# A change to a kernel

A Trainium2 kernel in Tile for eight cores. Each change is traced through the code before it is run; then its result is given, and at the end why.

## The inputs

From the reference program:

~~~python
D_MODEL = 1024
BATCH = 1
SEQ = 1024
DEPTH = 1
N_ATT_HEADS = 8
ATT_HEAD_DIM = 64
ATT_WIDTH = N_ATT_HEADS * ATT_HEAD_DIM
KV_LATENT = 128
IDX_HEADS = 4
IDX_DIM = 64
TOPK_MAX = 256
Q_BLOCK = 128
N_MLP_GROUPS = 8
MLP_GROUP_DIM = 64
MLP_WIDTH = N_MLP_GROUPS * MLP_GROUP_DIM
CHUNK = 128
MIX_WIDTH = ATT_WIDTH + MLP_WIDTH
D_FF = 2816
DEEPNORM_ALPHA = float((2 * DEPTH) ** 0.25)
DEEPNORM_BETA = float((8 * DEPTH) ** -0.25)
LN_EPS = 1e-5
IN_COLS = ATT_WIDTH + KV_LATENT + IDX_HEADS * IDX_DIM + IDX_DIM + IDX_HEADS + 2 * MLP_WIDTH
SPLITS = tuple(np.cumsum([ATT_WIDTH, KV_LATENT, IDX_HEADS * IDX_DIM, IDX_DIM, IDX_HEADS]).tolist())
kernel_name = "hybrid_dsa_gmlp_macaron_deepnorm"
_first_inputs = setup_float32
_narrow_inputs = setup_float32
~~~

The reference program's inputs, by name, type and shape, before any split over the cores:

~~~text
x: bfloat16 [1, 1024, 1024]
ffn1_w1: bfloat16 [1, 1024, 2816]
ffn1_w3: bfloat16 [1, 1024, 2816]
ffn1_w2: bfloat16 [1, 2816, 1024]
ln1_g: bfloat16 [1, 1024]
ln1_b: bfloat16 [1, 1024]
w_in: bfloat16 [1, 1024, 1988]
kv_norm_g: bfloat16 [1, 128]
w_uk: bfloat16 [1, 8, 128, 64]
w_uv: bfloat16 [1, 8, 128, 64]
gmlp_ln_g: bfloat16 [1, 512]
gmlp_ln_b: bfloat16 [1, 512]
gmlp_ws: bfloat16 [1, 8, 128, 128]
gmlp_bs: bfloat16 [1, 8, 128]
w_out: bfloat16 [1, 1024, 1024]
ln2_g: bfloat16 [1, 1024]
ln2_b: bfloat16 [1, 1024]
ffn2_w1: bfloat16 [1, 1024, 2816]
ffn2_w3: bfloat16 [1, 1024, 2816]
ffn2_w2: bfloat16 [1, 2816, 1024]
ln3_g: bfloat16 [1, 1024]
ln3_b: bfloat16 [1, 1024]
~~~

## The kernel

This version passes the check below.

~~~python
import numpy as np
from concourse import mybir
import concourse.bass as bass
from concourse.libnrt import PhysicalAddress, get_dma_mask_from_physical, logical_to_physical_core_id
F32 = mybir.dt.float32
F16 = mybir.dt.float16
BF = mybir.dt.bfloat16
A = mybir.AluOpType
AF = mybir.ActivationFunctionType
POOL = mybir.EngineType.Pool
GROUP = [list(range(8))]
ALPHA = 2.0 ** 0.25
EPS = 1e-5
NIT = 12
BIG = 16384.0
TIE = 2.0 ** -12
S1 = 16.0
S2 = 64.0
SM = 16.0 * ALPHA
def input_shard_spec():
    return {
        "x": (None, ("core_a", "core_b"), None),
        "ffn1_w1": (None, None, "hbm"),
        "ffn1_w3": (None, None, "hbm"),
        "ffn1_w2": (None, "hbm", None),
    }
def kernel(tc, ins, outs):
    nc = tc.nc
    V, S, G, PE, SP = nc.vector, nc.scalar, nc.gpsimd, nc.tensor, nc.sync
    x = ins["x"][0]
    from contextlib import ExitStack
    with ExitStack() as es:
        C = es.enter_context(tc.sbuf_pool(name="const", bufs=1))
        W = es.enter_context(tc.sbuf_pool(name="wts", bufs=11))
        B = es.enter_context(tc.sbuf_pool(name="work", bufs=1))
        R2 = es.enter_context(tc.sbuf_pool(name="rot", bufs=2))
        P1 = es.enter_context(tc.psum_pool(name="one", bufs=4))
        P2 = es.enter_context(tc.psum_pool(name="two", bufs=2))
        def one(dt=F32, shape=(128, 512)):
            return P1.tile(list(shape), dt, name="one", tag="one")
        def two():
            return P2.tile([128, 1024], F32, name="two", tag="two")
        def chunk():
            return W.tile([128, 4096], BF, name="wchunk", tag="wchunk")
        def after(inst, dep):
            tc.add_manual_dep(inst.ins, dep.ins.name, mybir.DependencyInfo(mybir.DependencyClass.Sync, mybir.DependencyReason.DATA),
                              reason="keep the exchange's DMA window clear")
        rbuf = [C.tile([128, 512], F32, name="rbuf%d" % i) for i in range(2)]
        ki_all = C.tile([128, 8, 128], F16, name="ki_all")
        c_all = C.tile([128, 8, 256], F16, name="c_all")
        OUT = ((0, 256), (256, 384), (640, 384))
        yP = [C.tile([128, 8, n], BF, name="yP%d" % a) for a, n in OUT]
        cc = es.enter_context(tc.collective(
            replica_groups=GROUP,
            shared_outs=[rbuf[0][:], rbuf[1][:], ki_all[:], c_all[:]] + [y[:] for y in yP], sems=7))
        es.enter_context(tc.manual_schedule())
        xin = B.tile([128, 2048], BF, name="xin", tag="u")
        for i in range(2):
            SP.dma_start(out=xin[:, i * 1024:(i + 1) * 1024], in_=x[i * 128:(i + 1) * 128, :])
        w1v = ins["ffn1_w1"][0].rearrange("(k p) f -> p k f", p=128)
        w3v = ins["ffn1_w3"][0].rearrange("(k p) f -> p k f", p=128)
        w2v = ins["ffn1_w2"][0].rearrange("(t p) d -> p t d", p=128)
        NF1 = 11
        w1c, w3c, w2c = [], [], []
        for c0 in range(0, NF1, 4):
            n = min(4, NF1 - c0)
            t1, t3 = chunk(), chunk()
            v1 = t1[:].rearrange("p (k f) -> p k f", k=8)
            v3 = t3[:].rearrange("p (k f) -> p k f", k=8)
            step = 2 if c0 == 0 else n
            for s in range(0, n, step):
                m = min(step, n - s)
                a, b = (c0 + s) * 128, (c0 + s + m) * 128
                SP.dma_start(out=v1[:, :, s * 128:(s + m) * 128], in_=w1v[:, :, a:b])
                SP.dma_start(out=v3[:, :, s * 128:(s + m) * 128], in_=w3v[:, :, a:b])
            w1c.append(v1)
            w3c.append(v3)
        lnb = {}
        for nm in ("ln1_b", "ln2_b"):
            lnb[nm] = C.tile([8, 128], BF, name="rows_" + nm)
            SP.dma_start(out=lnb[nm][:], in_=ins[nm][0].rearrange("(k p) -> k p", p=128))
        wuk_n = C.tile([128, 8, 64], BF, name="wuk_n")
        SP.dma_start(out=wuk_n[:], in_=ins["w_uk"][0].rearrange("h c d -> c h d"))
        ws_n = C.tile([128, 8, 128], BF, name="ws_n")
        SP.dma_start(out=ws_n[:], in_=ins["gmlp_ws"][0].rearrange("g t s -> t g s"))
        for c0 in range(0, NF1, 4):
            n = min(4, NF1 - c0)
            t = chunk()
            v = t[:].rearrange("p (t d) -> p t d", t=4)
            SP.dma_start(out=v[:, 0:n, :], in_=w2v[:, c0:c0 + n, :])
            w2c.append(v)
        def bc_tile(nm, n):
            t = C.tile([128, n], BF, name="bc_" + nm, tag="bc_" + nm.replace("ln3", "ln1"))
            i = SP.dma_start(out=t[:], in_=ins[nm].broadcast_to([128, n]))
            return t, i
        win = ins["w_in"][0].rearrange("(k p) f -> p k f", p=128)
        def load_win(a, b):
            t = chunk()
            v = t[:].rearrange("p (k f) -> p k f", k=8)
            return v, SP.dma_start(out=v[:, :, 0:b - a], in_=win[:, :, a:b])
        wI, _ = load_win(512, 964)
        kvg, _ = bc_tile("kv_norm_g", 128)
        ones_h = C.tile([128, 128], F16, name="ones_h")
        idh = C.tile([128, 128], F16, name="idh")
        idb = C.tile([128, 128], BF, name="idb")
        G.memset(ones_h[:], 1.0)
        G.affine_select(out=idh[:], in_=ones_h[:], pattern=[[-1, 128]], base=0, channel_multiplier=1,
                        compare_op=A.is_equal, fill=0.0)
        V.tensor_copy(idb[:], idh[:])
        gpid = G.partition_id()
        tab = nc.inline_tensor(np.arange(1024, dtype=np.float32).reshape(1024, 1), name="qpos_table")
        qpos = C.tile([128, 1], F32, name="qpos")
        G.dma_start(out=qpos[:], in_=tab[bass.ds(gpid * 128, 128), :])
        jj = B.tile([128, 1024], F32, name="jj", tag="t4a")
        G.iota(jj[:], pattern=[[1, 1024]], base=0, channel_multiplier=0, allow_small_or_imprecise_dtypes=True)
        bsel = C.tile([8, 512], BF, name="bsel")
        G.memset(bsel[:], 1.0)
        G.affine_select(out=bsel[:], in_=bsel[:], pattern=[[1, 512]], base=0, channel_multiplier=-64,
                        compare_op=A.is_ge, fill=0.0)
        G.affine_select(out=bsel[:], in_=bsel[:], pattern=[[-1, 512]], base=63, channel_multiplier=64,
                        compare_op=A.is_ge, fill=0.0)
        rsel = C.tile([8, 1024], BF, name="rsel")
        G.memset(rsel[:], 1.0)
        G.affine_select(out=rsel[:], in_=rsel[:], pattern=[[1, 1024]], base=0, channel_multiplier=-128,
                        compare_op=A.is_ge, fill=0.0)
        G.affine_select(out=rsel[:], in_=rsel[:], pattern=[[-1, 1024]], base=127, channel_multiplier=128,
                        compare_op=A.is_ge, fill=0.0)
        idr = C.tile([128, 128], F16, name="idr")
        V.tensor_scalar(out=idr[:], in0=idh[:], scalar1=ALPHA / SM, scalar2=None, op0=A.mult)
        mhalf = C.tile([128, 1], F32, name="mhalf")
        V.memset(mhalf[:], -0.5)
        dum = C.tile([128, 1], F32, name="dum")
        zb = C.tile([128, 512], BF, name="zb")
        V.memset(zb[:], 0.0)
        def warm(n, rhs=None):
            d = one()
            for _ in range(n):
                PE.matmul(d[:], lhsT=idb[:], rhs=zb[:] if rhs is None else rhs, start=True, stop=True)
        warm(4)
        S.activation(out=dum[:], in_=mhalf[:], func=AF.Silu)
        xT = yP[0][:].rearrange("p a b -> p (a b)").rearrange("p (a b) -> p a b", a=8)
        for i in range(2):
            for hf in range(2):
                pt = one(BF, (128, 1024))
                for j in range(4):
                    k = hf * 4 + j
                    PE.transpose(pt[:, j * 128:(j + 1) * 128], xin[:, i * 1024 + k * 128:i * 1024 + (k + 1) * 128], idb[:])
                src = pt[:, 0:512].rearrange("p (k t) -> p k t", k=4)
                dst = xT[:, hf * 4:hf * 4 + 4, i * 128:(i + 1) * 128]
                if hf == 0:
                    S.activation(out=dst, in_=src, func=AF.Copy)
                else:
                    V.tensor_copy(dst, src)
        cm = C.tile([128, 1024], F16, name="cm")
        def mask_tables():
            cmx = B.tile([128, 1024], F32, name="cmx", tag="t4b")
            V.tensor_scalar(out=cmx[:], in0=jj[:], scalar1=qpos[:], scalar2=-40000.0, op0=A.is_gt, op1=A.mult)
            V.scalar_tensor_tensor(out=cm[:], in0=jj[:], scalar=-TIE, in1=cmx[:], op0=A.mult, op1=A.add)
        ta = B.tile([128, NIT, 3], F32, name="ta")
        tb = B.tile([128, NIT + 1, 3], F32, name="tb")
        tw = B.tile([128, NIT, 2], F32, name="tw")
        z3 = B.tile([128, 3], F32, name="z3")
        zm = B.tile([128, 3], F32, name="zm")
        zw = B.tile([128, 3], F32, name="zw")
        V.memset(ta[:], 1e9)
        V.memset(z3[:], 1e9)
        LO, HI, ZW = -BIG - 64.0, BIG + 64.0, 1024 * TIE
        for j, v in enumerate((-ZW / 2 - LO / 2, HI / 2 + ZW / 2, LO / 2)):
            V.memset(zm[:, j:j + 1], v)
        for j, v in enumerate((ZW + LO, HI - ZW, -LO)):
            V.memset(zw[:, j:j + 1], v)
        for i in range(NIT):
            V.memset(tw[:, i, 0:1], 2.0 ** -(i + 1))
            V.memset(tw[:, i, 1:2], -2.0 ** -(i + 1) if i == NIT - 1 else -2.0 ** -(i + 2))
        vpar = V.partition_id() % 2
        hT = yP[2][:].bitcast(F16).rearrange("p a b -> p (a b)")[:, 0:NF1 * 256].rearrange("p (a b) -> p a b", a=NF1)
        for f0 in range(0, NF1, 2):
            n = min(2, NF1 - f0)
            pa, pb = one(), one()
            for wc, ps in ((w1c, pa), (w3c, pb)):
                for j in range(n):
                    f = f0 + j
                    for k in range(8):
                        PE.matmul(ps[:, j * 256:(j + 1) * 256],
                                  lhsT=wc[f // 4][:, k, (f % 4) * 128:(f % 4 + 1) * 128],
                                  rhs=xT[:, k, :], start=(k == 0), stop=(k == 7))
            sl = R2.tile([128, 512], F32, name="silu", tag="p")
            w = n * 256
            S.activation(out=sl[:, :w], in_=pa[:, :w], func=AF.Silu)
            pv3, sv3 = (t[:, :w].rearrange("p (f t) -> p f t", f=n) for t in (pb, sl))
            for i in range(2):
                slot = (vpar if i == 0 else 1 - vpar) * 128
                V.scalar_tensor_tensor(out=hT[:, f0:f0 + n, bass.ds(slot, 128)], in0=pv3[:, :, i * 128:(i + 1) * 128],
                                       scalar=1.0 / S1, in1=sv3[:, :, i * 128:(i + 1) * 128], op0=A.mult, op1=A.mult)
            if f0 == 6:
                mask_tables()
        wukT = C.tile([128, 4, 128], BF, name="wukT")
        pt = one(BF, (128, 1024))
        for j in range(4):
            PE.transpose(pt[:, j * 128:(j + 1) * 128], wuk_n[:, 2 * j:2 * j + 2, :].rearrange("p a d -> p (a d)"), idb[:])
        V.tensor_copy(wukT[:].rearrange("p a b -> p (a b)"), pt[:, 0:512])
        G.affine_select(out=ws_n[:], in_=ws_n[:], pattern=[[0, 8], [-1, 128]], base=0, channel_multiplier=1,
                        compare_op=A.is_ge, fill=0.0)
        wsT = C.tile([128, 8, 128], BF, name="wsT")
        pt = one(BF, (128, 1024))
        for j in range(8):
            PE.transpose(pt[:, j * 128:(j + 1) * 128], ws_n[:, j, :], idb[:])
        V.tensor_copy(wsT[:].rearrange("p a b -> p (a b)"), pt[:])
        PIECES = ((0, 512), (512, 320), (832, 192))
        def ffn_half(y, piece, hv, wcs, nf):
            a, n = piece
            for f in range(nf):
                PE.matmul(y[:, 0:n], lhsT=hv(f),
                          rhs=wcs[f // 4][:, f % 4, a:a + n],
                          start=(f == 0), stop=(f == nf - 1))
        wki2 = C.tile([128, 8, 128], BF, name="wki2")
        for i in range(2):
            V.tensor_copy(wki2[:, :, i * 64:(i + 1) * 64], wI[:, :, 384:448])
        ysend = [B.tile([128, 512], F32, name="ysend%d" % i, tag=("t4a", "sc")[i]) for i in range(2)]
        xr = B.tile([128, 1024], F32, name="xr", tag="t4b")
        for n in range(2):
            yo = one()
            ffn_half(yo, (n * 512, 512), lambda f: hT[:, f, 128:256], w2c, NF1)
            gate0 = S.activation(out=ysend[n][:], in_=yo[:], func=AF.Copy, scale=S1 / (2 * ALPHA))
            if n == 0:
                g1, d = bc_tile("ln1_g", 1024)
                after(d, gate0)
                b1, _ = bc_tile("ln1_b", 1024)
            for arm in tc.SwitchCoreId([POOL], n=128):
                pe = PhysicalAddress.from_phys(arm.pa.phys ^ 1)
                cc.remote_dma(rbuf[n][:], ysend[n][:], remote_sem=cc.sems[5 + n], pid=pe.pnc, routing_id=pe.rid,
                              dma_engine_mask=get_dma_mask_from_physical(arm.pa.phys, pe.phys))
            cc.wait_inc(cc.sems[5 + n], 16, acquire=[rbuf[n][:]])
            V.tensor_tensor(out=xr[:, n * 512:(n + 1) * 512], in0=xin[:, bass.ds(vpar * 1024 + n * 512, 512)],
                                    in1=rbuf[n][:], op=A.add)
        wQ, d = load_win(0, 512)
        after(d, gate0)
        wZ1, _ = load_win(1476, 1988)
        bs_n = C.tile([8, 128], BF, name="bs_n")
        SP.dma_start(out=bs_n[:], in_=ins["gmlp_bs"][0])
        def residual_stats(ps, scale, res, name, pieces):
            u = B.tile([128, 1024], F32, name="u", tag="u")
            st = B.tile([128, len(ps), 6], F32, name="st_" + name)
            for i, (a, n) in enumerate(pieces):
                sl = slice(a, a + n)
                V.scalar_tensor_tensor(out=u[:, sl], in0=ps[i][:, 0:n], scalar=scale, in1=res[:, sl], op0=A.mult, op1=A.add)
                V.bn_stats(out=st[:, i, :], in_=u[:, sl])
            return u, st
        def moments(st, eps, name):
            mv = B.tile([128, 2], F32, name="mv_" + name)
            V.bn_aggr(out=mv[:], in_=st[:].rearrange("p a b -> p (a b)"))
            ve = B.tile([128, 1], F32, name="ve_" + name)
            V.tensor_scalar(out=ve[:], in0=mv[:, 1:2], scalar1=eps, scalar2=None, op0=A.add)
            rs = B.tile([128, 1], F32, name="rs_" + name)
            G.tensor_tensor(out=rs[:], in0=ve[:], in1=mhalf[:], op=A.pow)
            return mv, rs
        def shifts(rows):
            pts = []
            for hf in range(2):
                pt = one()
                PE.matmul(pt[:], lhsT=rows[:], rhs=rsel[:, hf * 512:(hf + 1) * 512], start=True, stop=False)
                pts.append(pt)
            return pts
        def norm_T(halves, mv, rs, g, pts):
            vs, res = [], []
            for i in range(2):
                v = B.tile([128, 512], F16, name="xn%d" % i, tag="xn%d" % i)
                V.scalar_tensor_tensor(out=v[:], in0=halves[i], scalar=mv[:, 0:1], in1=g[:, i * 512:(i + 1) * 512],
                                       op0=A.subtract, op1=A.mult)
                vs.append(v)
            dgr = B.tile([128, 128], F16, name="dgr", tag="dgr")
            S.activation(out=dgr[:], in_=idh[:], func=AF.Copy, scale=rs[:])
            for hf in range(2):
                pt = pts[hf]
                xt = B.tile([128, 4, 128], F16, name="xnT%d" % hf, tag="xnT%d" % hf)
                for j in range(4):
                    PE.matmul(pt[:, j * 128:(j + 1) * 128], lhsT=vs[hf][:, j * 128:(j + 1) * 128], rhs=dgr[:],
                              start=False, stop=(j == 3))
                if hf == 0:
                    S.activation(out=xt[:].rearrange("p a b -> p (a b)"), in_=pt[:], func=AF.Copy)
                else:
                    V.tensor_copy(xt[:].rearrange("p a b -> p (a b)"), pt[:])
                res.append(xt)
            return vs, lambda k: res[k // 4][:, k % 4, :]
        yw = [one() for _ in PIECES]
        for n, pc in enumerate(PIECES):
            ffn_half(yw[n], pc, lambda f: hT[:, f, 0:128], w2c, NF1)
        pts = shifts(lnb["ln1_b"])
        warm(4)
        u1, st1 = residual_stats(yw, S1 / (2 * ALPHA), xr, "l1", PIECES)
        mv1, rs1 = moments(st1, EPS / ALPHA ** 2, "l1")
        xn1, x1T = norm_T([u1[:, 0:512], u1[:, 512:1024]], mv1, rs1, g1, pts)
        pk = one()
        for k in range(8):
            PE.matmul(pk[:, 0:128], lhsT=wki2[:, k, :], rhs=x1T(k), start=(k == 0), stop=(k == 7))
        kib = B.tile([128, 128], F16, name="kib")
        S.activation(out=kib[:], in_=pk[:, 0:128], func=AF.Copy)
        inc = cc.remote_dma_broadcast_einops(ki_all[:], kib[:], remote_sem=cc.sems[0], repeat="R p f -> S p R f")
        cc.wait_inc(cc.sems[0], inc, acquire=[ki_all[:]])
        pc = one()
        for k in range(8):
            PE.matmul(pc[:, 0:128], lhsT=x1T(k), rhs=wI[:, k, 0:128], start=(k == 0), stop=(k == 7))
        for k in range(8):
            PE.matmul(pc[:, 128:132], lhsT=x1T(k), rhs=wI[:, k, 448:452], start=(k == 0), stop=(k == 7))
        sq = B.tile([128, 128], F32, name="sq")
        ssq = B.tile([128, 1], F32, name="ssq")
        S.activation(out=sq[:], in_=pc[:, 0:128], func=AF.Square, accum_out=ssq[:])
        msq = B.tile([128, 1], F32, name="msq")
        V.tensor_scalar(out=msq[:], in0=ssq[:], scalar1=1.0 / 128, scalar2=EPS, op0=A.mult, op1=A.add)
        crs = B.tile([128, 1], F32, name="crs")
        G.tensor_tensor(out=crs[:], in0=msq[:], in1=mhalf[:], op=A.pow)
        wis = B.tile([128, 4], F32, name="wis")
        V.tensor_scalar(out=wis[:], in0=pc[:, 128:132], scalar1=0.5 / 8.0, scalar2=None, op0=A.mult)
        dg = B.tile([128, 4, 128], F16, name="dg")
        cb = B.tile([128, 256], F16, name="cb")
        V.scalar_tensor_tensor(out=cb[:, 0:128], in0=pc[:, 0:128], scalar=crs[:], in1=kvg[:], op0=A.mult, op1=A.mult)
        pq = one()
        for j in range(2):
            for k in range(8):
                PE.matmul(pq[:, j * 128:(j + 1) * 128], lhsT=wI[:, k, 128 + j * 128:256 + j * 128], rhs=x1T(k),
                          start=(k == 0), stop=(k == 7))
        acc2 = [two(), two()]
        acc = [t[:, 0:512] for t in acc2]
        def fill(n):
            for _ in range(n):
                PE.matmul(acc2[0][:, 512:1024], lhsT=idb[:], rhs=zb[:], start=True, stop=True)
        pqq = acc2[1][:, 512:1024]
        def q_part(js):
            for j in js:
                for k in range(8):
                    PE.matmul(pqq[:, j * 128:(j + 1) * 128], lhsT=wQ[:, k, j * 128:(j + 1) * 128], rhs=x1T(k),
                              start=(k == 0), stop=(k == 7))
        q_part((0,))
        pt = one(F16, (128, 1024))
        PE.transpose(pt[:, 0:128], cb[:, 0:128], idh[:])
        V.tensor_copy(cb[:, 128:256], pt[:, 0:128])
        inc = cc.remote_dma_broadcast_einops(c_all[:], cb[:], remote_sem=cc.sems[1], repeat="R p f -> S p R f")
        cc.wait_inc(cc.sems[1], inc, acquire=[c_all[:]])
        for h in range(4):
            gate3 = V.tensor_scalar(out=dg[:, h, :], in0=idh[:], scalar1=wis[:, h:h + 1], scalar2=None, op0=A.mult)
        wZ0, d = load_win(964, 1476)
        after(d, gate3)
        qiT = B.tile([128, 2, 128], F16, name="qiT")
        S.activation(out=qiT[:].rearrange("p a b -> p (a b)"), in_=pq[:, 0:256], func=AF.Copy)
        S.activation(out=dum[:], in_=mhalf[:], func=AF.Gelu_apprx_tanh)
        qT = B.tile([128, 4, 128], F16, name="qT")
        rl = [R2.tile([128, 1024], F16, name="rl%d" % h, tag=("p", "ms")[h % 2]) for h in range(4)]
        def logits(h, n):
            lo = 64 * (h % 2)
            lg = one()
            PE.matmul(lg[:], lhsT=qiT[lo:lo + 64, h // 2, :], rhs=ki_all[lo:lo + 64, 4 * n:4 * n + 4, :],
                      start=True, stop=True)
            if n == 0:
                S.activation(out=rl[h][:, 0:512], in_=lg[:], func=AF.Relu)
            else:
                V.tensor_scalar(out=rl[h][:, 512:1024], in0=lg[:], scalar1=0.0, scalar2=None, op0=A.max)
        def weigh(h):
            for n in (1, 0):
                i = PE.matmul(acc[n], lhsT=dg[:, h, :], rhs=rl[h][:, n * 512:(n + 1) * 512],
                              start=(h == 0), stop=(h == 3))
            return i
        fill(3)
        for h, n in ((0, 0), (1, 1), (0, 1), (1, 0)):
            logits(h, n)
        for n in range(2):
            logits(2, n)
        weigh(0)
        for n in (1, 0):
            logits(3, n)
        for h in range(1, 4):
            gate2 = weigh(h)
        glg, d = bc_tile("gmlp_ln_g", 512)
        after(d, gate2)
        glb, _ = bc_tile("gmlp_ln_b", 512)
        wuv = C.tile([128, 8, 64], BF, name="wuv")
        SP.dma_start(out=wuv[:], in_=ins["w_uv"][0].rearrange("h c d -> c h d"))
        wo_v = ins["w_out"][0].rearrange("(t p) d -> p t d", p=128)
        woc = []
        for i in range(2):
            t = chunk()
            v = t[:].rearrange("p (t d) -> p t d", t=4)
            SP.dma_start(out=v[:], in_=wo_v[:, 4 * i:4 * i + 4, :])
            woc.append(v)
        g2, _ = bc_tile("ln2_g", 1024)
        b2, _ = bc_tile("ln2_b", 1024)
        NF2 = 22
        w1v = ins["ffn2_w1"][0].rearrange("(k p) f -> p k f", p=128)
        w3v = ins["ffn2_w3"][0].rearrange("(k p) f -> p k f", p=128)
        w2v = ins["ffn2_w2"][0].rearrange("(t p) d -> p t d", p=128)
        f1c, f3c, f2c = [], [], []
        for c0 in range(0, NF2, 4):
            n = min(4, NF2 - c0)
            for wv, lst in ((w1v, f1c), (w3v, f3c)):
                t = chunk()
                v = t[:].rearrange("p (k f) -> p k f", k=8)
                SP.dma_start(out=v[:, :, 0:n * 128], in_=wv[:, :, c0 * 128:(c0 + n) * 128])
                lst.append(v)
        for c0 in range(0, NF2, 4):
            n = min(4, NF2 - c0)
            t = chunk()
            v = t[:].rearrange("p (t d) -> p t d", t=4)
            SP.dma_start(out=v[:, 0:n, :], in_=w2v[:, c0:c0 + n, :])
            f2c.append(v)
        g3, _ = bc_tile("ln3_g", 1024)
        b3, _ = bc_tile("ln3_b", 1024)
        ax1 = B.tile([128, 1024], F32, name="ax1", tag="t4b")
        ax16 = B.tile([128, 1024], F16, name="ax16", tag="u")
        def residual2():
            for i in range(2):
                sl = slice(i * 512, (i + 1) * 512)
                S.activation(out=ax1[:, sl], in_=xn1[i][:], func=AF.Copy, scale=rs1[:])
                G.tensor_tensor(out=ax1[:, sl], in0=ax1[:, sl], in1=b1[:, sl], op=A.add)
        am2 = B.tile([128, 2], F32, name="am2")
        for n in (1, 0):
            V.tensor_reduce(out=am2[:, n:n + 1], in_=acc[n], op=A.max, axis=mybir.AxisListType.X,
                            apply_absolute_value=True)
        amax = B.tile([128, 1], F32, name="amax")
        V.tensor_scalar(out=amax[:], in0=am2[:, 0:1], scalar1=am2[:, 1:2], scalar2=1.0 / BIG, op0=A.max, op1=A.mult)
        V.tensor_scalar(out=amax[:], in0=amax[:], scalar1=1e-30, scalar2=None, op0=A.max)
        ainv = B.tile([128, 1], F32, name="ainv")
        V.reciprocal(out=ainv[:], in_=amax[:])
        sn = B.tile([128, 1024], F16, name="sn")
        sn1 = B.tile([128, 512], F16, name="sn1", tag="vl")
        V.scalar_tensor_tensor(out=sn[:, 0:512], in0=acc[0], scalar=ainv[:], in1=cm[:, 0:512], op0=A.mult, op1=A.add)
        S.activation(out=sn1[:], in_=acc[1], func=AF.Copy, scale=ainv[:])
        V.tensor_tensor(out=sn[:, 512:1024], in0=sn1[:], in1=cm[:, 512:1024], op=A.add)
        ug = B.tile([128, 512], F16, name="ug")
        vg = B.tile([128, 512], F32, name="vg", tag="vg")
        vn = B.tile([128, 512], F32, name="vn", tag="vn")
        vl = B.tile([128, 512], F16, name="vl", tag="vl")
        gsum = B.tile([128, 1], F32, name="gsum")
        gssq = B.tile([128, 1], F32, name="gssq")
        gnm = B.tile([128, 1], F32, name="gnm")
        gve = B.tile([128, 1], F32, name="gve")
        grs = B.tile([128, 1], F32, name="grs")
        def gate_part(dst, wz):
            pz = one()
            for k in range(8):
                PE.matmul(pz[:], lhsT=x1T(k), rhs=wz[:, k, :], start=(k == 0), stop=(k == 7))
            if dst is vg:
                S.activation(out=vg[:], in_=pz[:], func=AF.Gelu_apprx_tanh, accum_out=gsum[:])
                G.tensor_scalar(out=gnm[:], in0=gsum[:], scalar1=-1.0 / 512, scalar2=None, op0=A.mult)
                S.activation(out=vn[:], in_=vg[:], func=AF.Square, bias=gnm[:], accum_out=gssq[:])
                G.tensor_scalar(out=gve[:], in0=gssq[:], scalar1=1.0 / 512, scalar2=EPS, op0=A.mult, op1=A.add)
                G.tensor_tensor(out=grs[:], in0=gve[:], in1=mhalf[:], op=A.pow)
                G.tensor_tensor(out=gnm[:], in0=gnm[:], in1=grs[:], op=A.mult)
            else:
                S.activation(out=ug[:], in_=pz[:], func=AF.Gelu_apprx_tanh)
        gate_part(vg, wZ1)
        q_part((1, 2, 3))
        S.activation(out=qT[:].rearrange("p a b -> p (a b)"), in_=pqq, func=AF.Copy)
        pab = two()
        for h in range(8):
            lo = 64 * (h % 2)
            a = lo * 8 + (h // 2) * 128
            PE.matmul(pab[:, a:a + 128], lhsT=wukT[lo:lo + 64, h // 2, :], rhs=qT[lo:lo + 64, h // 2, :],
                      start=True, stop=True)
        S.activation(out=vn[:], in_=vg[:], func=AF.Identity, scale=grs[:], bias=gnm[:])
        G.tensor_tensor(out=vn[:], in0=vn[:], in1=glg[:], op=A.mult)
        G.tensor_tensor(out=vl[:], in0=vn[:], in1=glb[:], op=A.add)
        gate_part(ug, wZ0)
        qab = B.tile([128, 8, 128], F16, name="qab")
        S.activation(out=qab[:].rearrange("p (i r) b -> p r i b", r=2), in_=pab[:].rearrange("p (r i b) -> p r i b", r=2, i=4),
                     func=AF.Copy, scale=0.125)
        S.activation(out=dum[:], in_=mhalf[:], func=AF.Exp)
        scrs = [B.tile([128, 1024], F16, name="scr%d" % i, tag=t) for i, t in ((0, "sc"), (1, "t4a"))]
        scr = scrs[0]
        scr3 = B.tile([128, 3], F32, name="scr3")
        V.tensor_scalar(out=scr[:], in0=sn[:], scalar1=-ZW + TIE / 2, scalar2=0.0, op0=A.is_ge, op1=A.add, accum_out=z3[:, 0:1])
        V.tensor_scalar(out=scrs[1][:], in0=sn[:], scalar1=TIE / 2, scalar2=0.0, op0=A.is_ge, op1=A.add, accum_out=z3[:, 1:2])
        wid = B.tile([128, 1], F32, name="wid")
        scr3b = B.tile([128, 3], F32, name="scr3b")
        V.scalar_tensor_tensor(out=scr3[:], in0=z3[:], scalar=255.5, in1=zm[:], op0=A.is_ge, op1=A.mult,
                               accum_out=tb[:, 0, 1:2])
        V.scalar_tensor_tensor(out=scr3b[:], in0=z3[:], scalar=255.5, in1=zw[:], op0=A.is_ge, op1=A.mult, accum_out=wid[:])
        def probe(i):
            scr = scrs[i % 2]
            V.tensor_scalar(out=scr[:], in0=sn[:], scalar1=tb[:, i, 1:2], scalar2=0.0, op0=A.is_ge, op1=A.add,
                            accum_out=ta[:, i, 0:1])
            if i == 0:
                V.tensor_scalar(out=tb[:, 0:NIT, 0:3:2], in0=tw[:], scalar1=wid[:], scalar2=None, op0=A.mult)
            return V.scalar_tensor_tensor(out=scr3[:], in0=ta[:, i, :], scalar=255.5, in1=tb[:, i, :], op0=A.is_ge, op1=A.mult,
                                          accum_out=tb[:, i + 1, 1:2])
        def paced(dep, n):
            d = one()
            for j in range(n):
                i = PE.matmul(d[:], lhsT=idb[:], rhs=zb[:], start=True, stop=True)
                if j == 0:
                    after(i, dep)
        mb = B.tile([128, 1024], BF, name="mb")
        gmT = B.tile([128, 4, 128], F16, name="gmT")
        def gm_trans():
            pt = one(F16, (128, 1024))
            for j in range(4):
                PE.transpose(pt[:, j * 128:(j + 1) * 128], gm[:, j * 128:(j + 1) * 128], idh[:])
            S.activation(out=gmT[:].rearrange("p a b -> p (a b)"), in_=pt[:, 0:512], func=AF.Copy)
        rsum = B.tile([128, 8], F32, name="rsum")
        rinv = B.tile([128, 8], F32, name="rinv")
        nmx = B.tile([128, 8], F32, name="nmx")
        ss, mss, ps, pTs, pos = ({} for _ in range(5))
        def scores(h):
            s = two()
            for n in range(2):
                PE.matmul(s[:, n * 512:(n + 1) * 512], lhsT=qab[:, h, :], rhs=c_all[:, 4 * n:4 * n + 4, 128:256],
                          start=True, stop=True)
            ss[h] = s
        def maxes(h):
            rowmax(h)
            expo(h)
        def rowmax(h):
            ms = R2.tile([128, 1024], F32, name="ms", tag="ms")
            V.tensor_tensor_reduce(out=ms[:], in0=ss[h][:], in1=mb[:], op0=A.add, op1=A.min, scale=-1.0, scalar=3e38,
                                   accum_out=nmx[:, h:h + 1])
            mss[h] = ms
        def expo(h):
            p = R2.tile([128, 1024], F16, name="p", tag="p")
            S.activation(out=p[:], in_=mss[h][:], func=AF.Exp, scale=-1.0, bias=nmx[:, h:h + 1], accum_out=rsum[:, h:h + 1])
            ps[h] = p
        def part(k):
            return (0, k) if k < 3 else (1, k - 3)
        def trans(h):
            if h == 6:
                pts = [P2.tile([128, 2048], F16, name="two", tag="two") for _ in range(2)]
            else:
                pts = [one(F16, (128, 1024)), one(F16, (128, 1024))]
            for k in range(8):
                t, j = part(k)
                PE.transpose(pts[t][:, j * 128:(j + 1) * 128], ps[h][:, k * 128:(k + 1) * 128], idh[:])
            b = R2.tile([128, 640], F16, name="pTb", tag="pTb")
            a = R2.tile([128, 384], F16, name="pTa", tag="pTa")
            pTs[h] = (a, b, pts)
            trans_out(h)
        def trans_out(h):
            a, b, pts = pTs[h]
            if h == 6:
                V.tensor_copy(a[:], pts[0][:, 0:384])
            else:
                S.activation(out=a[:], in_=pts[0][:, 0:384], func=AF.Copy)
            V.tensor_copy(b[:], pts[1][:, 0:640])
        def values(h):
            if h in (0, 4, 7):
                pos[h] = (one(), h)
            else:
                pos[h] = pos[h - 1]
            po, h0 = pos[h]
            for k in range(8):
                t, j = part(k)
                PE.matmul(po[:, (h - h0) * 128:(h - h0 + 1) * 128], lhsT=c_all[:, k, 0:128],
                          rhs=pTs[h][t][:, j * 128:(j + 1) * 128], start=(k == 0), stop=(k == 7))
        oT = B.tile([128, 8, 128], F16, name="oT")
        att = B.tile([128, 512], F16, name="att")
        attT = {}
        def latent(h0, h1):
            po = pos[h0][0]
            dst, src = oT[:, h0:h1, :].rearrange("p a b -> p (a b)"), po[:, 0:(h1 - h0) * 128]
            if h0 == 4:
                V.tensor_scalar(out=dst, in0=src, scalar1=1.0 / 64, scalar2=None, op0=A.mult)
            else:
                S.activation(out=dst, in_=src, func=AF.Copy, scale=1.0 / 64)
        def uv(pa, h0, h1):
            for h in range(h0, h1):
                PE.matmul(pa[:, (h % 4) * 64:(h % 4 + 1) * 64], lhsT=oT[:, h, :], rhs=wuv[:, h, :], start=True, stop=True)
        def norm(pa, h0, h1):
            n = h1 - h0
            c0 = h0 % 4 * 64
            V.tensor_tensor(out=att[:, h0 * 64:h1 * 64].rearrange("p (h d) -> p h d", h=n),
                            in0=pa[:, c0:c0 + n * 64].rearrange("p (h d) -> p h d", h=n),
                            in1=rinv[:, h0:h1].unsqueeze(2).broadcast_to([128, n, 64]), op=A.mult)
        def recip(h0, h1):
            hs = slice(h0, h1)
            V.tensor_scalar(out=rinv[:, hs], in0=rsum[:, hs], scalar1=SM / 64, scalar2=None, op0=A.mult)
            V.reciprocal(out=rinv[:, hs], in_=rinv[:, hs])
        def turn(j0, j1, on_dve=False):
            pt = one(F16, (128, 1024))
            t = B.tile([128, (j1 - j0) * 128], F16, name="attT%d" % j0)
            for j in range(j0, j1):
                PE.transpose(pt[:, (j - j0) * 128:(j - j0 + 1) * 128], att[:, j * 128:(j + 1) * 128], idh[:])
                attT[j] = t[:, (j - j0) * 128:(j - j0 + 1) * 128]
            if on_dve:
                V.tensor_copy(t[:], pt[:, 0:(j1 - j0) * 128])
            else:
                S.activation(out=t[:], in_=pt[:, 0:(j1 - j0) * 128], func=AF.Copy)
        for i in range(NIT):
            dep = probe(i)
            if i < NIT - 1:
                paced(dep, 2)
            if i == 2:
                pv = one()
                PE.matmul(pv[:], lhsT=bs_n[:], rhs=bsel[:], start=True, stop=False)
                for g in range(8):
                    PE.matmul(pv[:, g * 64:(g + 1) * 64], lhsT=wsT[:, g, :], rhs=vl[:, g * 64:(g + 1) * 64], start=False, stop=(g == 7))
                svs = B.tile([128, 512], F32, name="svs", tag="vg")
                S.activation(out=svs[:], in_=pv[:], func=AF.Copy, scale=1.0 / SM)
                gm = B.tile([128, 512], F16, name="gm", tag="vl")
                G.tensor_tensor(out=gm[:], in0=svs[:], in1=ug[:], op=A.mult)
                residual2()
            if i == 4:
                scores(0)
                scores(1)
            if i == 5:
                gm_trans()
            if i == 7:
                for n in range(2):
                    sl = slice(n * 512, (n + 1) * 512)
                    y = one()
                    for j in range(4):
                        PE.matmul(y[:], lhsT=gmT[:, j, :], rhs=woc[1][:, j, sl], start=(j == 0), stop=(j == 3))
                    gr = B.tile([128, 512], F32, name="gr%d" % n, tag=("vn", "vg")[n])
                    S.activation(out=gr[:], in_=y[:], func=AF.Copy, scale=SM / ALPHA)
                    G.tensor_tensor(out=ax16[:, sl], in0=ax1[:, sl], in1=gr[:], op=A.add)
        V.tensor_scalar(out=mb[:], in0=sn[:], scalar1=tb[:, NIT, 1:2], scalar2=-1e30, op0=A.is_lt, op1=A.mult)
        maxes(0)
        maxes(1)
        HALVES = ((0, 512), (512, 512))
        def out_proj(j):
            for i, (a, n) in enumerate(HALVES):
                PE.matmul(ym[i], lhsT=attT[j], rhs=woc[0][:, j, a:a + n], start=False, stop=False)
        for h in range(7):
            if h + 2 < 8:
                scores(h + 2)
                rowmax(h + 2)
            trans(h)
            if h + 2 < 8:
                expo(h + 2)
            if h > 0:
                values(h - 1)
        latent(0, 4)
        values(6)
        ym = [two()[:, 0:512] for _ in HALVES]
        latent(4, 7)
        recip(0, 7)
        trans(7)
        pa = one()
        uv(pa, 0, 4)
        norm(pa, 0, 4)
        pa = one()
        uv(pa, 4, 7)
        norm(pa, 4, 7)
        values(7)
        recip(7, 8)
        PE.matmul(ym[0], lhsT=idr[:], rhs=ax16[:, 0:512], start=True, stop=False)
        latent(7, 8)
        turn(0, 3)
        pb = one()
        uv(pb, 7, 8)
        norm(pb, 7, 8)
        PE.matmul(ym[1], lhsT=idr[:], rhs=ax16[:, 512:1024], start=True, stop=False)
        out_proj(0)
        turn(3, 4)
        out_proj(1)
        S.activation(out=dum[:], in_=mhalf[:], func=AF.Silu)
        for i, (a, n) in enumerate(HALVES):
            for j in (2, 3):
                PE.matmul(ym[i], lhsT=attT[j], rhs=woc[0][:, j, a:a + n], start=False, stop=(j == 3))
        pts = shifts(lnb["ln2_b"])
        warm(5)
        st2 = B.tile([128, 2, 6], F32, name="st_l2")
        for i in range(2):
            V.bn_stats(out=st2[:, i, :], in_=ym[i])
        mv2, rs2 = moments(st2, EPS / SM ** 2, "l2")
        xn2, x2T = norm_T(ym, mv2, rs2, g2, pts)
        ax2 = B.tile([128, 1024], F32, name="ax2", tag="t4a")
        for i in range(2):
            sl = slice(i * 512, (i + 1) * 512)
            S.activation(out=ax2[:, sl], in_=xn2[i][:], func=AF.Copy, scale=rs2[:])
            G.tensor_tensor(out=ax2[:, sl], in0=ax2[:, sl], in1=b2[:, sl], op=A.add)
        h2 = B.tile([128, NF2, 128], F16, name="h2", tag="hT")
        for f0 in range(0, NF2, 4):
            n = min(4, NF2 - f0)
            pa, pb = one(), one()
            for wc, pp in ((f1c, pa), (f3c, pb)):
                for j in range(n):
                    f = f0 + j
                    for k in range(8):
                        PE.matmul(pp[:, j * 128:(j + 1) * 128], lhsT=wc[f // 4][:, k, (f % 4) * 128:(f % 4 + 1) * 128],
                                  rhs=x2T(k), start=(k == 0), stop=(k == 7))
            sl = R2.tile([128, 512], F32, name="silu", tag="p")
            w = n * 128
            S.activation(out=sl[:, :w], in_=pa[:, :w], func=AF.Silu)
            V.scalar_tensor_tensor(out=h2[:, f0:f0 + n, :].rearrange("p f t -> p (f t)"), in0=pb[:, :w],
                                   scalar=1.0 / S2, in1=sl[:, :w], op0=A.mult, op1=A.mult)
        pid = nc.partition_id()
        PIECES = ((0, 512), (512, 384), (896, 128))
        y2 = [one() for _ in PIECES]
        for n, pc in enumerate(PIECES):
            ffn_half(y2[n], pc, lambda f: h2[:, f, :], f2c, NF2)
        u3, st3 = residual_stats(y2, S2 / (2 * ALPHA), ax2, "l3", PIECES)
        mv3, rs3 = moments(st3, EPS / ALPHA ** 2, "l3")
        vo = [B.tile([128, n], F16, name="vo%d" % i, tag=("xn0", "xn1", "vl")[i]) for i, (a, n) in enumerate(OUT)]
        yo16 = [B.tile([128, n], BF, name="yo16_%d" % i) for i, (a, n) in enumerate(OUT)]
        def centered(i):
            a, n = OUT[i]
            V.scalar_tensor_tensor(out=vo[i][:], in0=u3[:, a:a + n], scalar=mv3[:, 0:1], in1=g3[:, a:a + n],
                                   op0=A.subtract, op1=A.mult)
        def scaled(i):
            S.activation(out=vs3[i][:], in_=vo[i][:], func=AF.Copy, scale=rs3[:])
        vs3 = [B.tile([128, n], F16, name="vs3_%d" % i, tag=("xnT0", "xnT1", "mb")[i]) for i, (a, n) in enumerate(OUT)]
        for i in range(2):
            centered(i)
        for i in range(3):
            if i < 2:
                scaled(i)
        for i, ((a, n), dst) in enumerate(zip(OUT, yP)):
            if i == 1:
                centered(2)
                scaled(2)
            V.tensor_tensor(out=yo16[i][:], in0=vs3[i][:], in1=b3[:, a:a + n], op=A.add)
            for arm in tc.SwitchCoreId([POOL], n=256):
                base, me = arm.logical - arm.logical % 8, arm.logical % 8
                dp = logical_to_physical_core_id(base, arm.node_id_4)
                pe = PhysicalAddress.from_phys(dp)
                if me != 0:
                    cc.remote_dma(dst[:, me, :], yo16[i][:], remote_sem=cc.sems[2 + i], pid=pe.pnc, routing_id=pe.rid,
                                  dma_engine_mask=get_dma_mask_from_physical(arm.pa.phys, dp))
                else:
                    tot = sum(bin(get_dma_mask_from_physical(logical_to_physical_core_id(base + s, arm.node_id_4), dp)).count("1")
                              for s in range(1, 8))
                    cc.wait_inc(cc.sems[2 + i], tot, acquire=[dst[:]])
        ov = outs[0][0].rearrange("(r p) d -> p r d", p=128)
        with tc.If(pid == 0):
            for (a, n), y in zip(OUT, yo16):
                SP.dma_start(out=ov[:, 0, a:a + n], in_=y[:])
            for (a, n), dst in zip(OUT, yP):
                SP.dma_start(out=ov[:, 1:8, a:a + n], in_=dst[:, 1:8, :])
~~~

## The check

Each version is built for the chip and then run in the instruction-level simulator with its race detector on. The run must end, and the outputs must be finite and agree with the reference within bounds. A version can fail by a data race, a semaphore race, a deadlock, NaN or inf, wrong values, a read of memory that it has not written, or a refusal by the build. The simulator fills memory that was never written with NaN and refuses most reads of bytes that still belong to an earlier tile. Tile gives a tile its slot at its first write; tiles of one tag take their slots in the order in which the code first writes them, while other ready work may be reordered; a deadlock over slots is found when the kernel is built.

## Change 1, to the kernel above

~~~diff
--- before.py
+++ after.py
@@ -256,9 +256,9 @@
             return mv, rs
         def shifts(rows):
             pts = []
-            for hf in range(2):
+            for q in range(4):
                 pt = one()
-                PE.matmul(pt[:], lhsT=rows[:], rhs=rsel[:, hf * 512:(hf + 1) * 512], start=True, stop=False)
+                PE.matmul(pt[:, 0:256], lhsT=rows[:], rhs=rsel[:, q * 256:(q + 1) * 256], start=True, stop=False)
                 pts.append(pt)
             return pts
         def norm_T(halves, mv, rs, g, pts):
@@ -270,23 +270,24 @@
                 vs.append(v)
             dgr = B.tile([128, 128], F16, name="dgr", tag="dgr")
             S.activation(out=dgr[:], in_=idh[:], func=AF.Copy, scale=rs[:])
-            for hf in range(2):
-                pt = pts[hf]
-                xt = B.tile([128, 4, 128], F16, name="xnT%d" % hf, tag="xnT%d" % hf)
-                for j in range(4):
-                    PE.matmul(pt[:, j * 128:(j + 1) * 128], lhsT=vs[hf][:, j * 128:(j + 1) * 128], rhs=dgr[:],
-                              start=False, stop=(j == 3))
-                if hf == 0:
-                    S.activation(out=xt[:].rearrange("p a b -> p (a b)"), in_=pt[:], func=AF.Copy)
+            for q in range(4):
+                xt = B.tile([128, 2, 128], F16, name="xnT%d" % q, tag="xnT%d" % q)
+                for j in range(2):
+                    a = (q % 2) * 256 + j * 128
+                    PE.matmul(pts[q][:, j * 128:(j + 1) * 128], lhsT=vs[q // 2][:, a:a + 128], rhs=dgr[:],
+                              start=False, stop=(j == 1))
+                dst = xt[:].rearrange("p a b -> p (a b)")
+                if q % 2 == 0:
+                    S.activation(out=dst, in_=pts[q][:, 0:256], func=AF.Copy)
                 else:
-                    V.tensor_copy(xt[:].rearrange("p a b -> p (a b)"), pt[:])
+                    V.tensor_copy(dst, pts[q][:, 0:256])
                 res.append(xt)
-            return vs, lambda k: res[k // 4][:, k % 4, :]
+            return vs, lambda k: res[k // 2][:, k % 2, :]
         yw = [one() for _ in PIECES]
         for n, pc in enumerate(PIECES):
             ffn_half(yw[n], pc, lambda f: hT[:, f, 0:128], w2c, NF1)
+        warm(4)
         pts = shifts(lnb["ln1_b"])
-        warm(4)
         u1, st1 = residual_stats(yw, S1 / (2 * ALPHA), xr, "l1", PIECES)
         mv1, rs1 = moments(st1, EPS / ALPHA ** 2, "l1")
         xn1, x1T = norm_T([u1[:, 0:512], u1[:, 512:1024]], mv1, rs1, g1, pts)
@@ -345,25 +346,25 @@
         S.activation(out=dum[:], in_=mhalf[:], func=AF.Gelu_apprx_tanh)
         qT = B.tile([128, 4, 128], F16, name="qT")
         rl = [R2.tile([128, 1024], F16, name="rl%d" % h, tag=("p", "ms")[h % 2]) for h in range(4)]
-        def logits(h, n):
+        def logits(h, n, lg=None):
             lo = 64 * (h % 2)
-            lg = one()
-            PE.matmul(lg[:], lhsT=qiT[lo:lo + 64, h // 2, :], rhs=ki_all[lo:lo + 64, 4 * n:4 * n + 4, :],
+            lg = one()[:] if lg is None else lg
+            PE.matmul(lg, lhsT=qiT[lo:lo + 64, h // 2, :], rhs=ki_all[lo:lo + 64, 4 * n:4 * n + 4, :],
                       start=True, stop=True)
             if n == 0:
-                S.activation(out=rl[h][:, 0:512], in_=lg[:], func=AF.Relu)
+                S.activation(out=rl[h][:, 0:512], in_=lg, func=AF.Relu)
             else:
-                V.tensor_scalar(out=rl[h][:, 512:1024], in0=lg[:], scalar1=0.0, scalar2=None, op0=A.max)
+                V.tensor_scalar(out=rl[h][:, 512:1024], in0=lg, scalar1=0.0, scalar2=None, op0=A.max)
         def weigh(h):
             for n in (1, 0):
                 i = PE.matmul(acc[n], lhsT=dg[:, h, :], rhs=rl[h][:, n * 512:(n + 1) * 512],
                               start=(h == 0), stop=(h == 3))
             return i
         fill(3)
-        for h, n in ((0, 0), (1, 1), (0, 1), (1, 0)):
+        for h, n in ((0, 0), (0, 1), (1, 0), (1, 1)):
             logits(h, n)
-        for n in range(2):
-            logits(2, n)
+        logits(2, 0, acc2[0][:, 512:1024])
+        logits(2, 1)
         weigh(0)
         for n in (1, 0):
             logits(3, n)
@@ -628,32 +629,32 @@
         values(6)
         ym = [two()[:, 0:512] for _ in HALVES]
         latent(4, 7)
+        trans(7)
         recip(0, 7)
-        trans(7)
         pa = one()
         uv(pa, 0, 4)
         norm(pa, 0, 4)
         pa = one()
         uv(pa, 4, 7)
         norm(pa, 4, 7)
+        recip(7, 8)
+        for i, (a, n) in enumerate(HALVES):
+            PE.matmul(ym[i], lhsT=idr[:], rhs=ax16[:, a:a + n], start=True, stop=False)
         values(7)
-        recip(7, 8)
-        PE.matmul(ym[0], lhsT=idr[:], rhs=ax16[:, 0:512], start=True, stop=False)
         latent(7, 8)
-        turn(0, 3)
+        turn(0, 2)
         pb = one()
         uv(pb, 7, 8)
         norm(pb, 7, 8)
-        PE.matmul(ym[1], lhsT=idr[:], rhs=ax16[:, 512:1024], start=True, stop=False)
         out_proj(0)
-        turn(3, 4)
+        turn(2, 4)
         out_proj(1)
         S.activation(out=dum[:], in_=mhalf[:], func=AF.Silu)
         for i, (a, n) in enumerate(HALVES):
             for j in (2, 3):
                 PE.matmul(ym[i], lhsT=attT[j], rhs=woc[0][:, j, a:a + n], start=False, stop=(j == 3))
+        warm(5)
         pts = shifts(lnb["ln2_b"])
-        warm(5)
         st2 = B.tile([128, 2, 6], F32, name="st_l2")
         for i in range(2):
             V.bn_stats(out=st2[:, i, :], in_=ym[i])
@@ -694,7 +695,7 @@
                                    op0=A.subtract, op1=A.mult)
         def scaled(i):
             S.activation(out=vs3[i][:], in_=vo[i][:], func=AF.Copy, scale=rs3[:])
-        vs3 = [B.tile([128, n], F16, name="vs3_%d" % i, tag=("xnT0", "xnT1", "mb")[i]) for i, (a, n) in enumerate(OUT)]
+        vs3 = [B.tile([128, n], F16, name="vs3_%d" % i, tag=("vn", "mb", "qab")[i]) for i, (a, n) in enumerate(OUT)]
         for i in range(2):
             centered(i)
         for i in range(3):
~~~

### Trace

1. Hunks in order.
   - `shifts`: four `one` tiles instead of two, each written in columns 0:256 from `rsel`.
   - `norm_T`: four `xt` tiles `[128, 2, 128]` under tags xnT0..xnT3, and a new `k // 2` lookup.
   - LN1 and LN2 sites: `warm` moves ahead of `shifts`.
   - `logits`: optional PSUM target. The first four calls change order, and (2, 0) goes to `acc2[0][:, 512:1024]`.
   - Tail: `recip(0, 7)` goes after `trans(7)`. `recip(7, 8)` and both `idr` matmuls go before `values(7)`. `turn` splits 0-2 and 2-4.
   - `vs3`: tags become vn, mb, qab.

2. Values in `shifts`. q=0 takes `rsel` columns 0:256, the rows of k=0,1; q=3 takes 768:1024, the rows of k=6,7. Operands stay BF16 with 8 partitions.
   The `start=True` matmul clears the bits of the whole 2 KiB bank and sets those of columns 0:256. As the Trainium skill's PSUM page states, a later matmul without the flag adds where the bit is set.
   Both `start=False` matmuls, at 0:128 and 128:256, land inside that range. Columns 256:512 are never read, since the copies take `pts[q][:, 0:256]`. The accumulation is sound.

3. Indices in `norm_T`. For q=0, j=0, `a`=0 of `vs[0]`; for q=1, j=1, `a`=384 of `vs[0]`, which is k=3; for q=3, j=1, `a`=384 of `vs[1]`, which is k=7.
   The lookup gives k=3 as `res[1][:, 1, :]` and k=7 as `res[3][:, 1, :]`. These match, and each `xt` is written whole (256 columns) before use.

4. Can four `pts` starve the four `one` slots at LN1? `yw` holds three and `warm(4)` the fourth. Its tile has only PE accessors, so it frees once those finish.
   The four `pts` then need the slots of `yw0`, `yw1`, `yw2` and the warm tile. The `yw` tiles are freed by `in0=ps[i][:, 0:n]` in `residual_stats`, which reads `yw`, `xr` and nothing of `pts`.
   The tensor queue waits on the vector engine, and that vector work waits only on `yw` matmuls already issued and on `xr`. The original already had six tiles over four slots here, with `pts[1]` waiting on a `yw` reader that comes later in the code.
   Between `shifts` and the evacuation no other `one` tile is first written: `residual_stats` and `moments` take none. `pk` follows and waits on the ScalarE copy of `pts[0]`. There is no cycle.

5. LN2 site. The earlier `one` tiles (`trans(7)`, the two `pa`, `values(7)`, `pb`, two `turn`) all have readers ahead of `warm(5)`, needing nothing of `pts`. The moments read `ym`, in the other pool. The four `pts` get their slots, and the next `one` pair in the second FFN waits on their copies.

6. `logits(2, 0, acc2[0][:, 512:1024])`: does anything else live there? `fill(3)` writes it earlier on PE with `start=True` and nobody reads that result. The half is the second 2 KiB bank of a 4 KiB tile; `acc[0]` is the first.
   The logits matmul with `start=True` therefore clears no `acc[0]` bits, and ScalarE reading that half does not meet `weigh` writing `acc[0]`, since the banks differ. Step 1's `acc2[1]` neighbour `pqq` is in a different tile.
   The slot of `acc2[0]` is next taken by `pab` or `scores` tiles, and its release now includes the Relu, an access Tile tracks. `lg` is an AP in both branches (`one()[:]` or the slice), so its later uses are well formed.

7. Reordered logits. The tags `p` and `ms` have two slots: rl0 and rl2 on `p`, rl1 and rl3 on `ms`. First writes still run rl0, rl1, rl2, rl3.
   Four `one` tiles serve heads 0 and 1; (2, 1) waits on the (0, 0) Relu, issued ahead. `weigh(0)` needs both halves of rl0, written by calls 1 and 2. Every half is written once: n=0 by ScalarE, n=1 by VectorE.

8. Tail order. `recip(0, 7)` reads `rsum` 0:7, and `norm(pa, 0, 4)` comes after it. `recip(7, 8)` reads `rsum[:, 7]`, written by `expo(7)` in the h=5 trip; it writes only column 7 of `rinv`, before `norm(pb, 7, 8)`.
   Both `ym` tiles wait for the `two` tiles of `trans(6)`, whose readers are the `h == 6` vector copies issued earlier. `values(7)` behind them on PE is not needed by those copies.
   `ax16` was completed in the i == 7 probe trip. The second `idr` matmul now opens `ym[1]` before `out_proj(0)`, so `start=True` still precedes every accumulate into that bank.

9. Is `att` complete at each `turn`? `turn(0, 2)` reads columns 0:256, heads 0-3, filled by `norm(pa, 0, 4)`. `turn(2, 4)` reads 256:512, heads 4-7; 4-6 come from the second `norm`, 7 from `norm(pb, 7, 8)`, both printed earlier.
   `attT[2]` and `attT[3]` map to offsets 0 and 128 of `attT2`. `out_proj(1)` uses `attT[1]` from the first turn, so no key is missing.

10. `vs3` on new tags. vn held `gr0`, last read by the Pool add into `ax16`; mb was last read by `rowmax(7)`; qab by `scores(7)`. All precede the final norm, whose outputs they do not need.
    Sizes 512, 768 and 768 bytes fit the 2048-byte slots. The xnT tags total 4 × 512 = 2048 bytes as before, and attT 512 + 512 equals 768 + 256. SBUF does not grow.

11. Weighing. No hunk alters a semaphore or the exchange. The riskiest access is the set of four `pts` against four slots at LN1, closed by `residual_stats` reading `yw` with no need of `pts`. Next is the logits write into the spare half of `acc2[0]`, closed by its separate bank. The forecast is that the version should pass.

Verdict before the run: it passes the check (chance of passing: 90 in 100).

### Result

The version passed the check.

## Why change 1 passed

A near version deadlocked:

~~~text
concourse.bass_interp.DeadlockException: Deadlock detected!
Tile one_839 (needed by I-840, InstMatmult from kernel.py::138) is waiting for a slot of tag 'one' (without tag= or offset=, a tile's tag is its name) of pool 'one' (bufs=4); all of that tag's slots are held by one_831, one_833, one_835, one_837.
If the tiles on a line above must be live at the same time, raise bufs= for their tag or give some of them another tag.
Core 0, ins I-841, InstMatmult from kernel.py::138 deadlocked waiting for instruction I-840, InstMatmult from kernel.py::138 to start in instruction I-841
[cut]
~~~

From that version to this one:

~~~diff
--- before.py
+++ after.py
@@ -287,6 +287,6 @@
         for n, pc in enumerate(PIECES):
             ffn_half(yw[n], pc, lambda f: hT[:, f, 0:128], w2c, NF1)
+        warm(4)
         pts = shifts(lnb["ln1_b"])
-        warm(4)
         u1, st1 = residual_stats(yw, S1 / (2 * ALPHA), xr, "l1", PIECES)
         mv1, rs1 = moments(st1, EPS / ALPHA ** 2, "l1")
@@ -654,6 +654,6 @@
             for j in (2, 3):
                 PE.matmul(ym[i], lhsT=attT[j], rhs=woc[0][:, j, a:a + n], start=False, stop=(j == 3))
+        warm(5)
         pts = shifts(lnb["ln2_b"])
-        warm(5)
         st2 = B.tile([128, 2, 6], F32, name="st_l2")
         for i in range(2):
~~~

The easiest place to break is the `one` pool, with `bufs=4`. `shifts` now writes four tiles, and each stays live until its copy in `norm_T`, after the `start=False` matmuls there. So no fifth `one` tile may be first written between `shifts` and those copies. The order `warm(4)` then `pts = shifts(lnb["ln1_b"])` keeps that right, as does `warm(5)` before `shifts(lnb["ln2_b"])`. The warm tile has no reader and frees when its matmuls end. The other three slots come from `yw`, whose reader `residual_stats` needs nothing of `pts`.

The near version differs only in these two places. With `warm` after `shifts`, its `d = one()` is the fifth tile. The message fits: `one_839`, needed by I-840, waits while `one_831`, `one_833`, `one_835` and `one_837` hold all slots, and I-841 waits behind I-840. Both matmuls are reported at `kernel.py::138`, which in the printed kernel is the `PE.matmul` line of `warm`. In tag order the four tiles before the `warm` tile are the four `pts`, so these are the holders. The site is likely the first; the message does not name it. The `start=False` matmuls, on which the copies that release `pts` depend, stand behind `warm` on the tensor queue.

The slot count comes from the code and the message. The original order was safe because two `pts` and one warm tile need three slots. That the second site alone would deadlock is not run.

On a chip. No chip run of this version is shown, and a pass in the simulator leaves that open.

The trace in hindsight. Step 4 decided it, with "Between `shifts` and the evacuation no other `one` tile is first written" and the `yw` release; its count of six tiles in the original is right, 3 + 2 + 1. Step 5 makes the same check for LN2. One false reference: step 6 says "Step 1's `acc2[1]` neighbour `pqq`", but step 1 names neither `acc2[1]` nor `pqq`, only `acc2[0][:, 512:1024]`. The conclusion that `pqq` lies in another tile is correct. Step 11 cites the `yw` release as the closing line and leaves out the place of `warm`, which the near run shows to be equally necessary. The pass settles in the simulator the doubts on the spare half of `acc2[0]`, the reordered tail and the new `vs3` tags. No step rested on left-out lines.

To carry over. When a change raises the number of tiles of one tag held live at once up to `bufs`, check that no further tile of that tag is first written, even a reader-less warm-up tile, on the engine queue ahead of the instructions that lead to their release.
